# A change to a kernel

A Trainium2 kernel in Tile for eight cores. Each change is traced through the code before it is run; then its result is given, and at the end why.

## The inputs

From the reference program:

~~~python
D_MODEL = 1024
BATCH = 1
SEQ = 1024
DEPTH = 1
CHUNK = 128
GM_GROUPS = 8
GM_WIDTH = 512
GM_GROUP_DIM = GM_WIDTH // GM_GROUPS
N_HEADS = 8
N_KV_HEADS = 2
HEAD_DIM = 64
Q_PER_KV = N_HEADS // N_KV_HEADS
Q_WIDTH = N_HEADS * HEAD_DIM
KV_WIDTH = N_KV_HEADS * HEAD_DIM
WINDOW = 128
BLOCK = 128
N_BRANCH = 2
D_FF = ((-(-8 * D_MODEL // 3) + 255) // 256) * 256
IN_WIDTH = 2 * GM_WIDTH + Q_WIDTH + 2 * KV_WIDTH + N_BRANCH * D_MODEL
N_MOD = 6
EPS = 1e-6
NEG_INF = -1e30
kernel_name = "hybrid_gmlp_swa_alibi_adaln_encoder"
_drawn_inputs = setup_float32
def setup_float32(seed: int = 0) -> dict:
    key = jax.random.key(0)
    ks = jax.random.split(key, 20)
    f32 = jnp.float32
    def nrm(k, shape, scale):
        return jax.random.normal(k, shape, f32) * scale
    def gain(k, shape):
        return 1.0 + 0.02 * jax.random.normal(k, shape, f32)
    L, D = DEPTH, D_MODEL
    return {
        "x": nrm(ks[0], (BATCH, SEQ, D), 1.0),
        "c": nrm(ks[1], (BATCH, D), 1.0),
        "w_ada": nrm(ks[2], (L, D, N_MOD * D), 0.5 * D ** -0.5),
        "b_ada": nrm(ks[3], (L, N_MOD * D), 0.02),
        "norm1_g": gain(ks[4], (L, D)),
        "w_in": nrm(ks[5], (L, D, IN_WIDTH), D ** -0.5),
        "gm_v_g": gain(ks[6], (L, GM_WIDTH)),
        "gm_w_s": nrm(ks[7], (L, GM_GROUPS, CHUNK, CHUNK), CHUNK ** -0.5),
        "gm_b_s": gain(ks[8], (L, GM_GROUPS, CHUNK)),
        "q_norm_g": gain(ks[9], (L, HEAD_DIM)),
        "k_norm_g": gain(ks[10], (L, HEAD_DIM)),
        "attn_sink": nrm(ks[11], (L, N_HEADS), 0.5),
        "w_a": nrm(ks[12], (L, GM_WIDTH, D), GM_WIDTH ** -0.5),
        "w_b": nrm(ks[13], (L, Q_WIDTH, D), Q_WIDTH ** -0.5),
        "w_o": nrm(ks[14], (L, D, D), D ** -0.5),
        "norm2_g": gain(ks[15], (L, D)),
        "w_ffn_in": nrm(ks[16], (L, D, 2 * D_FF), D ** -0.5),
        "w_ffn_out": nrm(ks[17], (L, D_FF, D), D_FF ** -0.5),
    }
def setup_float32(seed=0):
    import zlib
    import numpy as np
    out = dict(_drawn_inputs(seed))
    spreads = {}
    factors = {'b_ada': 2.792,
     'norm1_g': 8.0,
     'gm_v_g': 8.0,
     'gm_b_s': 8.0,
     'q_norm_g': 8.0,
     'k_norm_g': 8.0,
     'attn_sink': 8.0,
     'norm2_g': 8.0}
    for name, (base, spread) in spreads.items():
        noise = np.random.default_rng([zlib.crc32(name.encode()), seed]).standard_normal(out[name].shape)
        drawn = base * np.exp(spread * noise) if base else spread * noise
        out[name] = __import__('jax').numpy.asarray(drawn.astype(out[name].dtype))
    for name, factor in factors.items():
        out[name] = (out[name] * factor).astype(out[name].dtype)
    return out
def setup_inputs():
    return {k: jnp.asarray(v).astype(jnp.bfloat16) for k, v in setup_float32(0).items()}
~~~

## The kernel

This version passes the check below. Parts that the changes do not touch are left out, as marked.

~~~python
import numpy as np
import ml_dtypes
import concourse.bass as bass
import concourse.tile as tile
from concourse import mybir
from concourse.masks import make_identity
from concourse.replica_groups import logical_to_physical_core_id as l2p
from concourse.libnrt import get_dma_mask_from_physical, CoreAddress
F32 = mybir.dt.float32
BF = mybir.dt.bfloat16
ALU = mybir.AluOpType
AF = mybir.ActivationFunctionType
ET = mybir.EngineType
MUL, ADD, MIN, POW = ALU.mult, ALU.add, ALU.min, ALU.pow
EPS = 1e-6
NFT = 11
PIECES = ((0, 0, 256), (0, 256, 256), (1, 0, 256), (1, 256, 256))
def input_shard_spec():
    return {
        "x": (None, ("core_a", "core_b"), None),
        "c": (None, ("core_a", "core_b", "hbm")),
        "w_ada": (None, ("core_a", "core_b", "hbm"), None),
        "gm_v_g": (None, "hbm"),
        "gm_w_s": (None, "hbm", None, None),
        "gm_b_s": (None, "hbm", None),
        "attn_sink": (None, "hbm"),
        "w_a": (None, None, "hbm"),
        "w_b": (None, None, "hbm"),
        "w_o": (None, "hbm", None),
        "w_ffn_out": (None, "hbm", None),
    }
def route(arm, dst_rank):
    base = arm.logical - arm.logical % 8
    to = l2p(base + dst_rank, arm.node_id_4)
    a = CoreAddress.from_physical(to)
    return dict(pid=a.pnc, routing_id=a.rid, dma_engine_mask=get_dma_mask_from_physical(arm.pa.phys, to))
def bias_table():
    tab = np.zeros((8, 128, 768), np.float32)
# ... lines 39 to 50 left out
def kernel(tc, ins, outs):
    nc = tc.nc
    V, S, G, PE, SP = nc.vector, nc.scalar, nc.gpsimd, nc.tensor, nc.sync
# ... lines 54 to 56 left out
    def after(d, other):
        tc.add_manual_dep(d.ins, other.ins.name, mybir.DependencyInfo(mybir.DependencyClass.Sync, mybir.DependencyReason.DATA), reason="queue depth")
    def load(dst, src, depth=3, dep=None):
        d = SP.dma_start(out=dst, in_=src)
        if dep is not None:
            after(d, dep)
        elif depth and len(loads) >= depth:
            after(d, loads[-depth])
        loads.append(d)
        return d
    def small(dst, src):
        SP.dma_start(out=dst, in_=src)
    with tc.sbuf_pool(name="sb", bufs=1) as sb, tc.sbuf_pool(name="wk", bufs=2) as wk, \
            tc.psum_pool(name="ps", bufs=8) as pp, \
            tc.manual_schedule(engines={ET.PE, ET.DVE, ET.Activation, ET.Pool, ET.SP}):
        def T(name, shape, dt=BF, on=None):
            return sb.tile(shape, dt, name=name, tag=on or name)
        def bank(shape, dt=F32):
            return pp.tile(shape, dt, name="bank", tag="bank")
        cs = T("cs", [128, 1]); ada1 = T("ada1", [128, 2048]); ada2 = T("ada2", [128, 4096])
        xs = T("xs", [128, 2, 1024])
        wqkv = T("wqkv", [128, 8, 384]); wv = T("wv", [128, 8, 256]); wu = T("wu", [128, 8, 256])
        wga = T("wga", [128, 8, 512]); wgb = T("wgb", [128, 8, 512])
        ws = T("ws", [128, 4, 128]); wsT = T("wsT", [128, 4, 128])
        base = T("base", [128, 768]); bias = T("bias", [128, 4, 768])
        wa = T("wa", [128, 4, 512]); wb = T("wb", [128, 4, 512]); wo = T("wo", [128, 4, 1024])
        wfi = [T(f"wfi{c}", [128, 2, 8, 512]) for c in range(2)]
        wfos = []
        pack = T("pack", [64, 128]); packq = T("packq", [2, 128]); sink = T("sink", [128, 4]); vgain = T("vgain", [128, 256])
        bsb = T("bsb", [128, 2, 128])
        all1 = T("all1", [128, 8, 16], F32); all2 = T("all2", [128, 8, 32], F32)
        kv = T("kv", [128, 4, 192])
        svx = T("svx", [128, 2], F32); svr = T("svr", [128, 2], F32)
        ina = T("ina", [128, 2, 2, 128]); inb = T("inb", [128, 2, 2, 128])
        inar = T("inar", [128, 2, 2, 128]); inbr = T("inbr", [128, 2, 2, 128])
        prx = T("prx", [128, 2, 8, 128])
        erx = T("erx", [128, 2, 512])
        gat = [T(f"gat{q}", [128, 8, n]) for q, (blk, c0, n) in enumerate(PIECES)]
        xT = T("xT", [128, 2, 8, 128]); hT = T("hT", [128, 8, 256])
        w_ada = ins["w_ada"][0]
        small(cs[:], ins["c"][0, :].unsqueeze(1))
        S.dma_start(out=xs[:, 0, :], in_=ins["x"][0, 0:128, :])
        S.dma_start(out=ada1[:], in_=w_ada[:, 0:2048])
        S.dma_start(out=xs[:, 1, :], in_=ins["x"][0, 128:256, :])
        rows = [(pack[0:48, :], ins["b_ada"][0, :].rearrange("(k p) -> k p", p=128))]
        for i, nm in enumerate(("norm1_g", "norm2_g")):
            rows.append((pack[48 + 8 * i:56 + 8 * i, :], ins[nm][0, :].rearrange("(k p) -> k p", p=128)))
        late = []
        for i, nm in enumerate(("q_norm_g", "k_norm_g")):
            late.append((packq[i:i + 1, :].rearrange("p (d n) -> p d n", d=2), ins[nm][0:1, :].unsqueeze(1).to_broadcast([1, 2, 64])))
        late.append((sink[:], ins["attn_sink"][0, :].partition_broadcast(128)))
        pid = SP.partition_id()
        h = pid % 2
        w_in = ins["w_in"][0].rearrange("(k p) n -> p k n", p=128)
        load(wqkv[:, 0:4, 0:256], w_in[:, 0:4, bass.ds(1024 + h * 256, 256)], depth=0)
        def load_kv(k0, dep=None):
            for j in (0, 1):
                load(wqkv[:, k0:k0 + 4, 256 + j * 64:320 + j * 64], w_in[:, k0:k0 + 4, bass.ds(1536 + j * 128 + h * 64, 64)], depth=0, dep=dep)
        load_kv(0)
        warm = T("warm", [128, 512])
# ... lines 117 to 122 left out
        V.memset(oneb[:], 1.0)
        nhalf = T("nhalf", [128, 12], F32)
        V.memset(nhalf[:], -0.5)
        idf = T("idf", [128, 128], F32); idb = T("idb", [128, 128])
        make_identity(nc, idf[:])
        for dst, src in rows:
            G.dma_start(out=dst, in_=src)
        V.tensor_copy(idb[:], idf[:])
        tiny = T("tiny", [128, 1], F32)
        S.activation(tiny[:], nhalf[:, 0:1], AF.Gelu_apprx_tanh)
        wt = bank([128, 512])
        def heat(n):
            for _ in range(n):
                PE.matmul(wt[:], warm[:, 0:128], warm[:], start=True, stop=True)
        heat(8)
        with tc.collective(replica_groups=[list(range(8))], sems=20,
                           shared_outs=[t[:] for t in (all1, all2, svr, inar, inbr, prx, erx, *gat)] + [kv[:, 0, :], kv[:, 3, :]]) as cc:
            sem = list(cc.sems)
            hp = G.partition_id() % 2
            nsem = [0]
            def newsem():
                nsem[0] += 1
                return sem[nsem[0] - 1]
            def p2p(*pairs, wait=True):
                ss = [newsem() for _ in pairs]
                for arm in tc.SwitchCoreId([ET.Pool], n=128):
                    for (dst, src), s in zip(pairs, ss):
                        cc.remote_dma(dst, src, remote_sem=s, **route(arm, arm.logical % 8 ^ 1))
                def got():
                    for (dst, src), s in zip(pairs, ss):
                        cc.wait_inc(s, 16, acquire=[dst])
                return got() if wait else got
            def hops(arm, src_rank):
                return bin(get_dma_mask_from_physical(l2p(arm.logical - arm.logical % 8 + src_rank, arm.node_id_4), arm.pa.phys)).count("1")
            th = T("th", [128, 1], F32); thc = T("thc", [128, 1], F32); cb = T("cb", [128, 1])
            S.activation(th[:], cs[:], AF.Tanh, scale=0.5)
            V.tensor_scalar(thc[:], th[:], 0.5, 0.5, MUL, ADD)
            V.tensor_tensor(cb[:], thc[:], cs[:], MUL)
            xh = T("xh", [128, 2, 1024])
            ss = T("ssx", [128, 2, 2], F32); sm = T("smx", [128, 2], F32); rs = T("rsx", [128, 2], F32)
            def sumsq(i):
                S.activation(xh[:, i, 0:512], xs[:, i, 0:512], AF.Square, scale=1.0 / 32, accum_out=ss[:, i, 0:1])
                V.tensor_tensor_reduce(xh[:, i, 512:1024], xs[:, i, 512:1024], xs[:, i, 512:1024], 1.0 / 1024, EPS, MUL, ADD, accum_out=ss[:, i, 1:2])
            def rstd(i):
                V.tensor_tensor(sm[:, i:i + 1], ss[:, i, 0:1], ss[:, i, 1:2], ADD)
                G.tensor_tensor(rs[:, i:i + 1], sm[:, i:i + 1], nhalf[:, 0:1], POW)
            xr = [bank([128, 8, 128], BF) for _ in range(2)]
            xp = [bank([128, 8, 128], BF) for _ in range(2)]
            def xtrans(dst, src, i):
                for k in range(8):
                    PE.transpose(dst[i][:, k, :], src[:, i, k * 128:k * 128 + 128], idb[:])
            def gemv(w, n):
                m = bank([128, n])
                for j in range(n):
                    PE.matmul(m[:, j:j + 1], w[:, j * 128:j * 128 + 128], cb[:], start=True, stop=True)
                return m
            def spread(m, every, n, name):
                part = T("gm" + name, [128, n], F32)
                d = V.tensor_copy(part[:], m[:])
                sm_ = newsem()
                inc = cc.remote_dma_broadcast_einops(every[:], part[:], remote_sem=sm_, repeat="R p f -> S p R f")
                return d, lambda: cc.wait_inc(sm_, inc, acquire=[every[:]])
            def gather_mod(every, n, bias_, name):
                t = T("md" + name, [128, n], F32)
                V.tensor_reduce(t[:], every[:].rearrange("p r f -> p f r"), mybir.AxisListType.X, ADD)
                V.tensor_tensor(t[:], t[:], bias_, ADD)
                return t
            def xnorm(i):
                V.tensor_scalar(xh[:, i, :], xs[:, i, :], rs[:, i:i + 1], None, MUL)
            sumsq(0)
            rstd(0)
            xtrans(xr, xs, 0)
            xnorm(0)
            m1 = gemv(ada1, 16)
            sent1, got1 = spread(m1, all1, 16, "1")
            sumsq(1)
            for dst, src in late:
                S.dma_start(out=dst, in_=src)
            rstd(1)
            xtrans(xp, xh, 0)
            xtrans(xr, xs, 1)
            pk = bank([128, 64], BF)
            PE.transpose(pk[:], pack[:], idb[0:64, 0:64])
            vec = T("vec", [128, 64], F32)
            V.tensor_copy(vec[:], pk[:])
            for c in (8, 32):
                V.tensor_scalar(vec[:, c:c + 8], vec[:, c:c + 8], 1.0, None, ADD)
            got1()
            load(wqkv[:, 4:8, 0:256], w_in[:, 4:8, bass.ds(1024 + h * 256, 256)], dep=sent1)
            load_kv(4)
            load(base[:], tab[bass.ds(pid * 128, 128), :], depth=0)
            load(wv[:, 0:4, :], w_in[:, 0:4, bass.ds(512 + h * 256, 256)], depth=0)
            load(wv[:, 4:8, :], w_in[:, 4:8, bass.ds(512 + h * 256, 256)])
            load(wu[:, 0:4, :], w_in[:, 0:4, bass.ds(h * 256, 256)])
            load(wu[:, 4:8, :], w_in[:, 4:8, bass.ds(h * 256, 256)])
            smalls = []
            smalls.append((vgain[:], ins["gm_v_g"][0, :].partition_broadcast(128)))
            for par in (0, 1):
                smalls.append((bsb[par * 64:par * 64 + 64, :, :], ins["gm_b_s"][0].rearrange("(gp par) t -> par gp t", par=2)[par].partition_broadcast(64)))
            for w, col in ((wga, 1792), (wgb, 2816)):
                for k0 in (0, 2, 4, 6):
                    load(w[:, k0:k0 + 2, :], w_in[:, k0:k0 + 2, bass.ds(col + h * 512, 512)])
                    if smalls:
                        small(*smalls.pop(0))
# ... lines 227 to 230 left out
            for w, nm in ((wa, "w_a"), (wb, "w_b")):
                r = ins[nm][0]
                load(w[:, 0:2, :], r[bass.ds(h * 256, 256), :].rearrange("(k p) n -> p k n", p=128))
                load(w[:, 2:4, :], r[bass.ds(256 - h * 256, 256), :].rearrange("(k p) n -> p k n", p=128))
            for k in range(4):
                load(wo[:, k, :], ins["w_o"][0, k * 128:k * 128 + 128, :])
            w_fi = ins["w_ffn_in"][0].rearrange("(k p) n -> p k n", p=128)
            fi = lambda gu, c: w_fi[:, :, bass.ds(h * 1408 + gu * 2816 + c * 512, 512 if c < 2 else 384)]
            def load_fi(c):
                for k0 in (0, 2, 4, 6):
                    for gu in (0, 1):
                        load(wfi[c][:, gu, k0:k0 + 2, :], fi(gu, c)[:, k0:k0 + 2, :])
            def load_fi2():
                for gu, on in enumerate(("ada2", "wqkv")):
                    w = T(f"wfi2{gu}", [128, 8, 384], on=on)
                    wfi2.append(w)
                    for k0, k1 in ((0, 3), (3, 6), (6, 8)):
                        load(w[:, k0:k1, :], fi(gu, 2)[:, k0:k1, :])
            wfi2 = []
            def load_fo():
                places = ((0, 2, "xs"), (2, 2, "xh"), (4, 2, "ada1"), (6, 2, "wv"), (8, 2, "wu"), (10, 1, "hT"))
                ws_ = [T(f"wfo{f0}", [128, nf, 1024], on=on) for f0, nf, on in places]
                for c0, off in ((512, 512 - h * 512), (0, h * 512)):
                    for w, (f0, nf, on) in zip(ws_, places):
                        src = ins["w_ffn_out"][0, f0 * 128:(f0 + nf) * 128, :].rearrange("(f p) n -> p f n", p=128)
                        load(w[:, :, c0:c0 + 512], src[:, :, bass.ds(off, 512)])
                for w, (f0, nf, on) in zip(ws_, places):
                    wfos.extend(w[:, f, :] for f in range(nf))
            load_fi(0)
            load_fi(1)
            md1 = gather_mod(all1, 16, vec[:, 0:16], "1")
            sh1 = md1[:, 0:8]
            a1 = T("a1", [128, 8], F32)
            xnorm(1)
            V.tensor_tensor(a1[:], md1[:, 8:16], vec[:, 48:56], MUL)
            heat(2)
            xtrans(xp, xh, 1)
            for k in range(8):
                for i in range(2):
                    if i == 0:
                        V.tensor_scalar(hT[:, k, 0:128], xp[0][:, k, :], a1[:, k:k + 1], sh1[:, k:k + 1], MUL, ADD)
                    else:
                        S.activation(hT[:, k, 128:256], xp[1][:, k, :], AF.Identity, bias=sh1[:, k:k + 1], scale=a1[:, k:k + 1])
            A = [bank([128, 384]) for _ in range(2)]
            VP = bank([128, 2, 256])
            def z_mm(out_, k, i, w):
                PE.matmul(out_, hT[:, k, i * 128:i * 128 + 128], w, start=k == 0, stop=k == 7)
            for k, i in [(0, 0), (1, 0)] + [(k + 2 * (1 - i), i) for k in range(6) for i in (1, 0)] + [(6, 1), (7, 1)]:
                z_mm(A[i][:], k, i, wqkv[:, k, :])
            uT = T("uT", [128, 2, 256])
            up = bank([128, 2, 256])
            qk = T("qk", [128, 2, 6, 64])
            ssk = T("ssk", [128, 2], F32); rk = T("rk", [128, 2], F32)
            ssq = T("ssq", [128, 2, 4], F32); rq = T("rq", [128, 2, 4], F32)
            gv = T("gv", [128, 2, 256]); vh = T("vh", [128, 2, 256])
            sqk = wk.tile([128, 2, 64], F32, name="sqk", bufs=1)
            sqq = [wk.tile([128, 4, 64], F32, name="sqq") for _ in range(2)]
            for i in range(2):
                S.activation(sqk[:, i, :], A[i][:, 256:320], AF.Square, scale=0.125, accum_out=ssk[:, i:i + 1])
            for i in range(2):
                S.activation(sqq[i][:], A[i][:, 0:256], AF.Square, scale=0.125)
            for i in range(2):
                S.activation(kv[:, 1 + i, 128:192], A[i][:, 320:384], AF.Copy)
# ... lines 294 to 327 left out
            for arm in tc.SwitchCoreId([ET.Pool], n=128):
                r = arm.logical % 8
                cc.remote_dma(kv[:, 3, :], kv[:, 1, :], remote_sem=sh, **route(arm, (r + 6) % 8))
                cc.remote_dma(kv[:, 0, :], kv[:, 2, :], remote_sem=sh, **route(arm, (r + 2) % 8))
                cc.wait_inc(sh, hops(arm, (r + 6) % 8) + hops(arm, (r + 2) % 8), acquire=[kv[:, 0, :], kv[:, 3, :]])
            S.activation(gv[:], VP[:], AF.Gelu_apprx_tanh)
            def vss(i):
                V.tensor_tensor_reduce(vh[:, i, :], gv[:, i, :], gv[:, i, :], 1.0, 0.0, MUL, ADD, accum_out=svx[:, i:i + 1])
            qT = T("qT", [128, 2, 2, 128])
            tq = bank([128, 2, 2, 128], BF)
            def qmul(i):
                V.tensor_tensor(qk[:, i, 0:4, :], A[i][:, 0:256].rearrange("p (a b) -> p a b", b=64), rq[:, i, :].unsqueeze(2).to_broadcast([128, 4, 64]), MUL)
            def qtrans(i):
                for hh in range(2):
                    PE.transpose(tq[:, i, hh, :], qk[:, i, 2 * hh:2 * hh + 2, :].rearrange("p a b -> p (a b)"), idb[:])
            def qevac(i):
                V.tensor_scalar(qT[:, i, :, :], tq[:, i, :, :], gqk[:, 0:1], None, MUL)
# ... lines 345 to 352 left out
            vss(1)
            got_sv = p2p((svr[:], svx[:]), wait=False)
            qmul(1)
            S.activation(uT[:], up[:], AF.Gelu_apprx_tanh)
# ... lines 357 to 359 left out
            def gate_mm(s, blk, gp=None, ts=range(4)):
                w = (wga, wgb)[s]
                gp = gp or bank([128, 4, 128])
                for t in ts:
                    for k in range(8):
                        PE.matmul(gp[:, t, :], w[:, k, t * 128:t * 128 + 128], hT[:, k, blk * 128:blk * 128 + 128], start=k == 0, stop=k == 7)
                return gp
            def gate(s, blk, gp=None, t0=0):
                S.activation(tg[s][:, blk, t0:4, :], (gp or gate_mm(s, blk))[:, t0:4, :], AF.Tanh, scale=0.5)
# ... lines 369 to 373 left out
            def logit(i, j):
                L = bank([128, 384])
                p0 = (j % 2) * 64
                PE.matmul(L[:], qT[p0:p0 + 64, i, j // 2, :], kv[p0:p0 + 64, i:i + 3, 0:128], start=True, stop=True)
                Ls[i, j] = L
            def smax(i, j):
                V.tensor_tensor_reduce(l2[j][:, 0:384], Ls[i, j][:], bias[:, j, i * 384:i * 384 + 384], 1.0, nsink[:, j:j + 1], ADD, MIN, accum_out=mn[:, i, j:j + 1])
                S.activation(pr[:, i, j, :], l2[j][:], AF.Exp, bias=mn[:, i, j:j + 1], scale=-1.0, accum_out=den[:, i, j:j + 1])
            def sdiv(i, j):
                V.reciprocal(rd[:, i, j:j + 1], den[:, i, j:j + 1])
                V.tensor_scalar(pr[:, i, j, 0:384], pr[:, i, j, 0:384], rd[:, i, j:j + 1], None, MUL)
            def ptrans(i):
                tps = []
                for hh in range(2):
                    tp = bank([128, 2, 3, 128], BF)
                    for jj in range(2):
                        for kb in range(3):
                            PE.transpose(tp[:, jj, kb, :], pr[:, i, 2 * hh + jj, kb * 128:kb * 128 + 128], idb[:])
                    tps.append(tp)
                return tps
            def pevac(i, hh, tps, eng):
                dst = pT[:, i, :, 2 * hh:2 * hh + 2, :].rearrange("p k j q -> p j k q")
                if eng is V:
                    V.tensor_copy(dst, tps[hh][:])
                else:
                    S.activation(dst, tps[hh][:], AF.Copy)
            def av_mm(i):
                O = bank([128, 2, 128])
                for par in range(2):
                    for kb in range(3):
                        PE.matmul(O[par * 64:par * 64 + 64, :, :], kv[:, i + kb, 128:192], pT[:, i, kb, par::2, :], start=kb == 0, stop=kb == 2)
                return O
            def av_send(i, O):
                V.tensor_copy(inb[:, i, :, :], O[:])
                return p2p((inbr[:, i, :, :], inb[:, i, :, :]), wait=False)
            ma = T("ma", [128, 2, 4, 128])
            mT = T("mT", [128, 2, 4, 128])
            def merge_mm(s, blk, t0, n):
                w, own, rcv = ((wa, ina, inar), (wb, inb, inbr))[s]
                ab = bank([128, n, 128])
                for t in range(n):
                    for k in range(4):
                        rhs = own[:, blk, k, :] if k < 2 else rcv[:, blk, k - 2, :]
                        PE.matmul(ab[:, t, :], w[:, k, (t0 + t) * 128:(t0 + t + 1) * 128], rhs, start=k == 0, stop=k == 3)
                return ab
            def merge_v(s, blk, t0, n, ab):
                dst = (ma, mT)[s][:, blk, t0:t0 + n, :]
                V.scalar_tensor_tensor(dst, tg[s][:, blk, t0:t0 + n, :], 1.0, ab[:], ADD, MUL)
                if s == 1:
                    V.tensor_tensor(dst, dst, ma[:, blk, t0:t0 + n, :], ADD)
            def merge(s, blk):
                n = 4 if s == 0 else 2
                for t0 in range(0, 4, n):
                    merge_v(s, blk, t0, n, merge_mm(s, blk, t0, n))
# ... lines 428 to 447 left out
            M = bank([128, 2, 2, 128])
# ... lines 449 to 454 left out
            mix = wk.tile([128, 2, 2, 128], F32, name="mix", bufs=1)
# ... lines 456 to 459 left out
            sdiv(0, 1)
            got_ina = p2p((inar[:], ina[:]), wait=False)
            sdiv(0, 2)
            sdiv(0, 3)
# ... lines 464 to 471 left out
            smax(1, 1)
            _, got2 = spread(m2, all2, 32, "2")
            got_ina()
            smax(1, 2)
            sdiv(1, 0)
            gp11 = gate_mm(1, 1, ts=(0, 1))
            S.activation(tg[1][:, 1, 0:2, :], gp11[:, 0:2, :], AF.Tanh, scale=0.5)
            O = av_mm(0)
            smax(1, 3)
            got_b0 = av_send(0, O)
            got2()
            sdiv(1, 1)
            sdiv(1, 2)
            sdiv(1, 3)
            merge(0, 0)
            tps = ptrans(1)
            pevac(1, 0, tps, V)
            pevac(1, 1, tps, S)
            merge(0, 1)
            md2 = gather_mod(all2, 32, vec[:, 16:48], "2")
            gt1h = T("gt1h", [128, 8], F32); a2 = T("a2", [128, 8], F32); gsel = T("gsel", [128, 4], F32)
            sh2 = md2[:, 8:16]
            V.tensor_scalar(gt1h[:], md2[:, 0:8], 0.5, None, MUL)
            V.tensor_tensor(a2[:], md2[:, 16:24], vec[:, 56:64], MUL)
            got_b0()
            merge_v(1, 0, 0, 2, merge_mm(1, 0, 0, 2))
            O = av_mm(1)
            got_b1 = av_send(1, O)
            merge_v(1, 0, 2, 2, merge_mm(1, 0, 2, 2))
            got_b1()
            load_fi2()
            load_fo()
            ptx = T("ptx", [128, 2, 8, 128])
            x1 = T("x1", [128, 2, 8, 128], on="wga")
            xa = T("xa", [128, 2, 8, 129], on="pr")
            hx = T("hx", [128, 2, 8, 129], on="pT")
            x1b = T("x1b", [128, 2, 4, 128])
            for blk in range(2):
                V.tensor_copy(hx[:, blk, :, 128], sh2)
                V.tensor_copy(xa[:, blk, :, 128], sh2)
            def wout(blk):
                po = [bank([128, 4, 128]) for _ in range(2)]
                for k0 in (0, 2):
                    for half in range(2):
                        for d in range(4):
                            for k in (k0, k0 + 1):
                                PE.matmul(po[half][:, d, :], wo[:, k, (half * 4 + d) * 128:(half * 4 + d + 1) * 128], mT[:, blk, k, :], start=k == 0 and d == 0, stop=k == 3 and d == 3)
                return po
            def wpost(blk, po):
                V.tensor_tensor(ptx[:, blk, 0:4, :], po[0][:], gt1h[:, 0:4].unsqueeze(2).to_broadcast([128, 4, 128]), MUL)
                for d in range(4, 8):
                    S.activation(ptx[:, blk, d, :], po[1][:, d - 4, :], AF.Copy, scale=gt1h[:, d:d + 1])
                p2p(*[(prx[:, blk, hf * 4:hf * 4 + 4, :], ptx[:, blk, hf * 4:hf * 4 + 4, :]) for hf in range(2)])
            rst = [T(f"rst{b}", [128, 128], F32) for b in range(2)]
            sq1s = []
            lo, hi = slice(0, 4), slice(4, 8)
            def xadd(blk, sl):
                V.tensor_tensor(x1[:, blk, sl, :], ptx[:, blk, sl, :], xT[:, blk, sl, :], ADD)
            def xsum(blk, sl):
                V.tensor_tensor(x1[:, blk, sl, :], x1[:, blk, sl, :], prx[:, blk, sl, :], ADD)
            def xa_s(blk):
                for d in range(4, 8):
                    S.activation(xa[:, blk, d, 0:128], x1[:, blk, d, :], AF.Copy, scale=a2[:, d:d + 1])
            def xa_v(blk):
                V.tensor_tensor(xa[:, blk, lo, 0:128], x1[:, blk, lo, :], a2[:, lo].unsqueeze(2).to_broadcast([128, 4, 128]), MUL)
            def square(blk):
                sq1 = wk.tile([128, 8, 128], BF, name="sq1")
                sq1s.append(sq1)
                S.activation(sq1[:], x1[:, blk, :, :], AF.Square)
            def own_cols(blk):
                G.tensor_copy(x1b[:, blk, :, :], x1[:, blk, bass.ds(hp * 4, 4), :])
            def stats(blk):
                st = bank([128, 1])
                for d in range(8):
                    PE.matmul(st[:], sq1s[blk][:, d, :], ones[:], start=d == 0, stop=d == 7)
                ms = wk.tile([128, 1], F32, name="ms2"); r2 = wk.tile([128, 1], F32, name="r2")
                V.tensor_scalar(ms[:], st[:], 1.0 / 1024, EPS, MUL, ADD)
                G.tensor_tensor(r2[:], ms[:], nhalf[:, 0:1], POW)
                return r2
            def spread_rows(blk, r2):
                dg = wk.tile([128, 128], F32, name="dg")
                V.tensor_scalar(dg[:], idf[:], r2[:, 0:1], None, MUL)
                rp = bank([128, 128])
                PE.matmul(rp[:], onesf[:], dg[:], start=True, stop=True)
                return rp
            def norm(blk, sl):
                V.tensor_tensor(hx[:, blk, sl, 0:128], xa[:, blk, sl, 0:128], rst[blk][:].unsqueeze(1).to_broadcast([128, 4, 128]), MUL)
            act = T("act", [128, 2, NFT, 128], on="bias")
            def ffn_in(blk, p, raw=False):
                gu = bank([128, 2, 129])
                for s in range(2):
                    w = wfi[p // 4][:, s, :, :] if p < 8 else wfi2[s]
                    for k in range(8):
                        PE.matmul(gu[:, s, :], w[:, k, (p % 4) * 128:(p % 4) * 128 + 128], (xa if raw else hx)[:, blk, k, :], start=k == 0, stop=k == 7)
                return gu
            todo = []
            def finish(keep=0):
                while len(todo) > keep:
                    blk, p, u, bu, sg = todo.pop(0)
                    V.scalar_tensor_tensor(act[:, blk, p, :], u, bu, sg[:], ADD, MUL)
            def ffn_act(blk, p, gu, raw=False):
                bg = wk.tile([128, 1], F32, name="bg", bufs=4)
                sg = wk.tile([128, 128], F32, name="sg", bufs=4)
                V.tensor_copy(bg[:], gu[:, 0, 128:129])
                g, u = gu[:, 0, 0:128], gu[:, 1, 0:128]
                if raw:
                    gr = wk.tile([128, 2, 128], F32, name="gr", bufs=3)
                    V.tensor_tensor(gr[:], gu[:, :, 0:128], rst[blk][:].unsqueeze(1).to_broadcast([128, 2, 128]), MUL)
                    g, u = gr[:, 0, :], gr[:, 1, :]
                S.activation(sg[:], g, AF.Silu, bias=bg[:, 0:1])
                todo.append((blk, p, u, gu[:, 1, 128:129], sg))
                finish(1)
            def residual(blk):
                tx = bank([128, 4, 128], BF)
                for d in range(4):
                    PE.transpose(tx[:, d, :], x1b[:, blk, d, :], idb[:])
                S.activation(x1t[:, blk, :], tx[:].rearrange("p a b -> p (a b)"), AF.Copy)
            def mm(blk, c0, n):
                op = bank([128, n])
                for f in range(NFT):
                    PE.matmul(op[:], act[:, blk, f, :], wfos[f][:, c0:c0 + n], start=f == 0, stop=f == NFT - 1)
                return op
            def ffn_out_other(blk):
                for c0 in (0, 256):
                    op = mm(blk, 512 + c0, 256)
                    S.activation(etx[:, blk, c0:c0 + 256], op[:], AF.Copy)
                    p2p((erx[:, blk, c0:c0 + 256], etx[:, blk, c0:c0 + 256]))
            def ffn_out_own(blk):
                bs = wk.tile([128, 512], F32, name="bs", bufs=1)
                for c0 in (0, 256):
                    sl = slice(c0, c0 + 256)
                    V.tensor_tensor(bs[:, sl], erx[:, blk, sl], gt2[:, sl], MUL)
                    V.tensor_tensor(bs[:, sl], bs[:, sl], x1t[:, blk, sl], ADD)
                for q, (b, c0, n) in enumerate(PIECES):
                    if b != blk:
                        continue
                    op = mm(blk, c0, n)
                    tm = wk.tile([128, 256], F32, name="tm")
                    V.tensor_tensor(tm[:, 0:n], op[:], gt2[:, c0:c0 + n], MUL)
                    V.tensor_tensor(gat[q][:, 0, :], tm[:, 0:n], bs[:, c0:c0 + n], ADD)
                mine = [(q, newsem()) for q, (b, c0, n) in enumerate(PIECES) if b == blk]
                for arm in tc.SwitchCoreId([ET.Pool], n=128):
                    r = arm.logical % 8
                    for q, s in mine:
                        if r:
                            cc.remote_dma(gat[q][:, r, :], gat[q][:, 0, :], remote_sem=s, **route(arm, 0))
                        else:
                            cc.wait_inc(s, sum(hops(arm, o) for o in range(1, 8)), acquire=[gat[q][:, 1:8, :]])
                for q, s in mine:
                    b, c0, n = PIECES[q]
                    dst = out[0].rearrange("(a b p) (hh c) -> b p a hh c", b=2, p=128, hh=2)[blk][:, :, :, c0:c0 + n]
                    src = gat[q][:].rearrange("p (a hh) c -> p a hh c", hh=2)
                    for hh in range(2):
                        SP.dma_start(out=dst[:, :, hh, :], in_=src[:, :, hh, :], cond=pid < 1)
            wpost(0, wout(0))
            merge_v(1, 1, 0, 2, merge_mm(1, 1, 0, 2))
            xadd(0, lo)
            gate(1, 1, gate_mm(1, 1, gp11, (2, 3)), 2)
            S.activation(tiny[:], nhalf[:, 0:1], AF.Silu)
            xadd(0, hi)
            merge_v(1, 1, 2, 2, merge_mm(1, 1, 2, 2))
            xsum(0, hi)
            xa_s(0)
            xsum(0, lo)
            xa_v(0)
            wpost(1, wout(1))
            square(0)
            own_cols(0)
            x1t = T("x1t", [128, 2, 512], on="tga")
            etx = T("etx", [128, 2, 512], on="tgb")
            gt2 = T("gt2", [128, 512], F32, on="mT")
            gd = T("gd", [128, 4, 128], on="base")
            xadd(1, lo)
            xadd(1, hi)
            raw = {}
            for p in (0, 1):
                raw[0, p] = ffn_in(0, p, True)
            r2 = stats(0)
            xsum(1, hi)
            raw[0, 2] = ffn_in(0, 2, True)
            rp = spread_rows(0, r2)
            xa_s(1)
            S.activation(rst[0][:], rp[:], AF.Copy)
            xsum(1, lo)
            xa_v(1)
            square(1)
            raw[0, 3] = ffn_in(0, 3, True)
            residual(0)
            own_cols(1)
            for p in (0, 1):
                raw[1, p] = ffn_in(1, p, True)
            for p in (0, 1, 2):
                ffn_act(0, p, raw[0, p], True)
            r2 = stats(1)
            norm(0, lo)
            raw[1, 2] = ffn_in(1, 2, True)
            rp = spread_rows(1, r2)
            S.activation(rst[1][:], rp[:], AF.Copy)
            norm(0, hi)
            ffn_act(0, 3, raw[0, 3], True)
            G.tensor_copy(gsel[:], md2[:, bass.ds(hp * 4 + 24, 4)])
            raw[1, 3] = ffn_in(1, 3, True)
            for p in range(4):
                ffn_act(1, p, raw[1, p], True)
                ffn_act(0, p + 4, ffn_in(0, p + 4))
                if p == 1:
                    norm(1, lo)
                    norm(1, hi)
            for p in range(4, 8):
                ffn_act(1, p, ffn_in(1, p))
                V.tensor_scalar(gd[:, p - 4, :], idb[:], gsel[:, p - 4:p - 3], None, MUL)
            residual(1)
            for p in range(8, NFT):
                ffn_act(0, p, ffn_in(0, p))
            gb = bank([128, 4, 128])
            PE.matmul(gb[:], oneb[:], gd[:], start=True, stop=True)
            S.activation(gt2[:], gb[:].rearrange("p a b -> p (a b)"), AF.Copy)
            gu = ffn_in(1, 8)
            finish()
            ffn_out_other(0)
# ... lines 692 to 699 left out
~~~

## The check

Each version is built for the chip and then run in the instruction-level simulator with its race detector on. The run must end, and the outputs must be finite and agree with the reference within bounds. A version can fail by a data race, a semaphore race, a deadlock, NaN or inf, wrong values, a read of memory that it has not written, or a refusal by the build. The simulator fills memory that was never written with NaN and refuses most reads of bytes that still belong to an earlier tile. Tile gives a tile its slot at its first write; tiles of one tag take their slots in the order in which the code first writes them, while other ready work may be reordered; a deadlock over slots is found when the kernel is built. The race detector takes semaphore waits and drains, with what follows from them, as order. Queue order serves between TensorE's matmuls and transposes, except in the row-tile case below; on another engine it does not order a compute instruction's write after an earlier compute instruction's read, whatever the distance. It also counts as data races, when nothing orders them, two engines on one PSUM bank and 32-partition quadrant, reads included; two matmuls from different row tiles of one tiling mode into one bank and quadrant; and two Pool instructions in which different Q7 cores both read or both write the same 16 partitions, the cores being counted from each operand's start partition. A wait on an engine's compute instruction covers its earlier compute instructions. Most reads of SBUF or PSUM bytes last written under another tensor's name are refused, padding included.

## Change 1, to the kernel above

~~~diff
--- before.py
+++ after.py
@@ -14,7 +14,7 @@
 MUL, ADD, MIN, POW = ALU.mult, ALU.add, ALU.min, ALU.pow
 EPS = 1e-6
 NFT = 11
-PIECES = ((0, 0, 256), (0, 256, 256), (1, 0, 256), (1, 256, 256))
+PIECES = ((0, 0, 2), (0, 2, 2), (1, 0, 1), (1, 1, 1), (1, 2, 1), (1, 3, 1))
 def input_shard_spec():
     return {
         "x": (None, ("core_a", "core_b"), None),
@@ -91,7 +91,7 @@
         inar = T("inar", [128, 2, 2, 128]); inbr = T("inbr", [128, 2, 2, 128])
         prx = T("prx", [128, 2, 8, 128])
         erx = T("erx", [128, 2, 512])
-        gat = [T(f"gat{q}", [128, 8, n]) for q, (blk, c0, n) in enumerate(PIECES)]
+        gat = [T(f"gat{q}", [128, 4, n, 2, 128]) for q, (blk, g0, n) in enumerate(PIECES)]
         xT = T("xT", [128, 2, 8, 128]); hT = T("hT", [128, 8, 256])
         w_ada = ins["w_ada"][0]
         small(cs[:], ins["c"][0, :].unsqueeze(1))
@@ -135,10 +135,11 @@
             for _ in range(n):
                 PE.matmul(wt[:], warm[:, 0:128], warm[:], start=True, stop=True)
         heat(8)
-        with tc.collective(replica_groups=[list(range(8))], sems=20,
+        with tc.collective(replica_groups=[list(range(8))], sems=22,
                            shared_outs=[t[:] for t in (all1, all2, svr, inar, inbr, prx, erx, *gat)] + [kv[:, 0, :], kv[:, 3, :]]) as cc:
             sem = list(cc.sems)
             hp = G.partition_id() % 2
+            hq = PE.partition_id() % 2
             nsem = [0]
             def newsem():
                 nsem[0] += 1
@@ -167,12 +168,14 @@
                 V.tensor_tensor(sm[:, i:i + 1], ss[:, i, 0:1], ss[:, i, 1:2], ADD)
                 G.tensor_tensor(rs[:, i:i + 1], sm[:, i:i + 1], nhalf[:, 0:1], POW)
             xr = [bank([128, 8, 128], BF) for _ in range(2)]
-            xp = [bank([128, 8, 128], BF) for _ in range(2)]
+            xp = bank([128, 8, 128], BF)
+            xq = [bank([128, 4, 128]) for _ in range(2)]
+            dgx = T("dgx", [128, 128])
             def xtrans(dst, src, i):
                 for k in range(8):
-                    PE.transpose(dst[i][:, k, :], src[:, i, k * 128:k * 128 + 128], idb[:])
-            def gemv(w, n):
-                m = bank([128, n])
+                    PE.transpose(dst[:, k, :], src[:, i, k * 128:k * 128 + 128], idb[:])
+            def gemv(w, n, m=None):
+                m = m or bank([128, n])
                 for j in range(n):
                     PE.matmul(m[:, j:j + 1], w[:, j * 128:j * 128 + 128], cb[:], start=True, stop=True)
                 return m
@@ -191,19 +194,20 @@
                 V.tensor_scalar(xh[:, i, :], xs[:, i, :], rs[:, i:i + 1], None, MUL)
             sumsq(0)
             rstd(0)
-            xtrans(xr, xs, 0)
+            xtrans(xr[0], xs, 0)
             xnorm(0)
-            m1 = gemv(ada1, 16)
+            m1 = gemv(ada1, 16, wt[:, 0:16])
             sent1, got1 = spread(m1, all1, 16, "1")
             sumsq(1)
             for dst, src in late:
                 S.dma_start(out=dst, in_=src)
-            rstd(1)
+            vec = T("vec", [128, 64], F32)
+            V.tensor_tensor(sm[:, 1:2], ss[:, 1, 0:1], ss[:, 1, 1:2], ADD)
+            G.tensor_tensor(rs[:, 1:2], sm[:, 1:2], nhalf[:, 0:1], POW)
             xtrans(xp, xh, 0)
-            xtrans(xr, xs, 1)
             pk = bank([128, 64], BF)
             PE.transpose(pk[:], pack[:], idb[0:64, 0:64])
-            vec = T("vec", [128, 64], F32)
+            xtrans(xr[1], xs, 1)
             V.tensor_copy(vec[:], pk[:])
             for c in (8, 32):
                 V.tensor_scalar(vec[:, c:c + 8], vec[:, c:c + 8], 1.0, None, ADD)
@@ -249,28 +253,29 @@
             wfi2 = []
             def load_fo():
                 places = ((0, 2, "xs"), (2, 2, "xh"), (4, 2, "ada1"), (6, 2, "wv"), (8, 2, "wu"), (10, 1, "hT"))
-                ws_ = [T(f"wfo{f0}", [128, nf, 1024], on=on) for f0, nf, on in places]
-                for c0, off in ((512, 512 - h * 512), (0, h * 512)):
-                    for w, (f0, nf, on) in zip(ws_, places):
-                        src = ins["w_ffn_out"][0, f0 * 128:(f0 + nf) * 128, :].rearrange("(f p) n -> p f n", p=128)
-                        load(w[:, :, c0:c0 + 512], src[:, :, bass.ds(off, 512)])
-                for w, (f0, nf, on) in zip(ws_, places):
-                    wfos.extend(w[:, f, :] for f in range(nf))
+                for half in range(2):
+                    for i, (f0, nf, on) in enumerate(places):
+                        if half == 0:
+                            w = T(f"wfo{f0}", [128, 2, nf, 512], on=on)
+                            wfos.extend((w, f) for f in range(nf))
+                        w = wfos[f0][0]
+                        src = ins["w_ffn_out"][0, f0 * 128:(f0 + nf) * 128, half * 512:half * 512 + 512]
+                        load(w[:, half, :, :], src.rearrange("(f p) n -> p f n", p=128))
             load_fi(0)
             load_fi(1)
+            V.tensor_scalar(dgx[:], idb[:], rs[:, 1:2], None, MUL)
             md1 = gather_mod(all1, 16, vec[:, 0:16], "1")
             sh1 = md1[:, 0:8]
             a1 = T("a1", [128, 8], F32)
-            xnorm(1)
             V.tensor_tensor(a1[:], md1[:, 8:16], vec[:, 48:56], MUL)
             heat(2)
-            xtrans(xp, xh, 1)
             for k in range(8):
-                for i in range(2):
-                    if i == 0:
-                        V.tensor_scalar(hT[:, k, 0:128], xp[0][:, k, :], a1[:, k:k + 1], sh1[:, k:k + 1], MUL, ADD)
-                    else:
-                        S.activation(hT[:, k, 128:256], xp[1][:, k, :], AF.Identity, bias=sh1[:, k:k + 1], scale=a1[:, k:k + 1])
+                PE.matmul(xq[k // 4][:, k % 4, :], xs[:, 1, k * 128:k * 128 + 128], dgx[:], start=True, stop=True)
+            for k in range(8):
+                V.tensor_scalar(hT[:, k, 0:128], xp[:, k, :], a1[:, k:k + 1], sh1[:, k:k + 1], MUL, ADD)
+                if k < 7:
+                    S.activation(hT[:, k, 128:256], xq[k // 4][:, k % 4, :], AF.Identity, bias=sh1[:, k:k + 1], scale=a1[:, k:k + 1])
+            V.tensor_scalar(hT[:, 7, 128:256], xq[1][:, 3, :], a1[:, 7:8], sh1[:, 7:8], MUL, ADD)
             A = [bank([128, 384]) for _ in range(2)]
             VP = bank([128, 2, 256])
             def z_mm(out_, k, i, w):
@@ -488,17 +493,17 @@
             pevac(1, 0, tps, V)
             pevac(1, 1, tps, S)
             merge(0, 1)
-            md2 = gather_mod(all2, 32, vec[:, 16:48], "2")
-            gt1h = T("gt1h", [128, 8], F32); a2 = T("a2", [128, 8], F32); gsel = T("gsel", [128, 4], F32)
-            sh2 = md2[:, 8:16]
-            V.tensor_scalar(gt1h[:], md2[:, 0:8], 0.5, None, MUL)
-            V.tensor_tensor(a2[:], md2[:, 16:24], vec[:, 56:64], MUL)
             got_b0()
             merge_v(1, 0, 0, 2, merge_mm(1, 0, 0, 2))
             O = av_mm(1)
             got_b1 = av_send(1, O)
             merge_v(1, 0, 2, 2, merge_mm(1, 0, 2, 2))
             got_b1()
+            md2 = gather_mod(all2, 32, vec[:, 16:48], "2")
+            gt1h = T("gt1h", [128, 8], F32); a2 = T("a2", [128, 8], F32); gsel = T("gsel", [128, 4], F32)
+            sh2 = md2[:, 8:16]
+            V.tensor_scalar(gt1h[:], md2[:, 0:8], 0.5, None, MUL)
+            V.tensor_tensor(a2[:], md2[:, 16:24], vec[:, 56:64], MUL)
             load_fi2()
             load_fo()
             ptx = T("ptx", [128, 2, 8, 128])
@@ -539,7 +544,7 @@
                 sq1s.append(sq1)
                 S.activation(sq1[:], x1[:, blk, :, :], AF.Square)
             def own_cols(blk):
-                G.tensor_copy(x1b[:, blk, :, :], x1[:, blk, bass.ds(hp * 4, 4), :])
+                G.tensor_copy(x1b[:, blk, :, :].unsqueeze(1), x1[:, blk, :, :].rearrange("p (g hh) t -> p hh g t", hh=2)[:, bass.ds(hp, 1), :, :])
             def stats(blk):
                 st = bank([128, 1])
                 for d in range(8):
@@ -586,43 +591,39 @@
                 for d in range(4):
                     PE.transpose(tx[:, d, :], x1b[:, blk, d, :], idb[:])
                 S.activation(x1t[:, blk, :], tx[:].rearrange("p a b -> p (a b)"), AF.Copy)
-            def mm(blk, c0, n):
-                op = bank([128, n])
+            def mm(blk, g0, n, side, add=None):
+                op = bank([128, n * 128])
                 for f in range(NFT):
-                    PE.matmul(op[:], act[:, blk, f, :], wfos[f][:, c0:c0 + n], start=f == 0, stop=f == NFT - 1)
+                    w, j = wfos[f]
+                    cols = w[:, g0 // 2, j, :].rearrange("p (g hh c) -> p hh g c", g=2, hh=2)[:, bass.ds(side, 1), g0 % 2:g0 % 2 + n, :]
+                    PE.matmul(op[:], act[:, blk, f, :], cols, start=f == 0, stop=f == NFT - 1 and add is None)
+                if add is not None:
+                    PE.matmul(op[:], idb[:], add, start=False, stop=True)
                 return op
             def ffn_out_other(blk):
-                for c0 in (0, 256):
-                    op = mm(blk, 512 + c0, 256)
-                    S.activation(etx[:, blk, c0:c0 + 256], op[:], AF.Copy)
-                    p2p((erx[:, blk, c0:c0 + 256], etx[:, blk, c0:c0 + 256]))
+                for g0 in (0, 2):
+                    op = mm(blk, g0, 2, 1 - hq)
+                    sl = slice(g0 * 128, g0 * 128 + 256)
+                    S.activation(etx[:, blk, sl], op[:], AF.Copy)
+                    p2p((erx[:, blk, sl], etx[:, blk, sl]))
             def ffn_out_own(blk):
-                bs = wk.tile([128, 512], F32, name="bs", bufs=1)
-                for c0 in (0, 256):
-                    sl = slice(c0, c0 + 256)
-                    V.tensor_tensor(bs[:, sl], erx[:, blk, sl], gt2[:, sl], MUL)
-                    V.tensor_tensor(bs[:, sl], bs[:, sl], x1t[:, blk, sl], ADD)
-                for q, (b, c0, n) in enumerate(PIECES):
-                    if b != blk:
-                        continue
-                    op = mm(blk, c0, n)
+                mine = [(q, newsem(), g0, n) for q, (b, g0, n) in enumerate(PIECES) if b == blk]
+                for q, s, g0, n in mine:
+                    sl = slice(g0 * 128, (g0 + n) * 128)
+                    op = mm(blk, g0, n, hq, erx[:, blk, sl])
                     tm = wk.tile([128, 256], F32, name="tm")
-                    V.tensor_tensor(tm[:, 0:n], op[:], gt2[:, c0:c0 + n], MUL)
-                    V.tensor_tensor(gat[q][:, 0, :], tm[:, 0:n], bs[:, c0:c0 + n], ADD)
-                mine = [(q, newsem()) for q, (b, c0, n) in enumerate(PIECES) if b == blk]
+                    V.tensor_tensor(tm[:, 0:n * 128], op[:], gt2[:, sl], MUL)
+                    V.tensor_tensor(gat[q][:, 0, :, 0, :], tm[:, 0:n * 128].rearrange("p (g c) -> p g c", c=128), x1t[:, blk, sl].rearrange("p (g c) -> p g c", c=128), ADD)
                 for arm in tc.SwitchCoreId([ET.Pool], n=128):
                     r = arm.logical % 8
-                    for q, s in mine:
+                    for q, s, g0, n in mine:
                         if r:
-                            cc.remote_dma(gat[q][:, r, :], gat[q][:, 0, :], remote_sem=s, **route(arm, 0))
+                            cc.remote_dma(gat[q][:, r // 2, :, r % 2, :], gat[q][:, 0, :, 0, :], remote_sem=s, **route(arm, 0))
                         else:
-                            cc.wait_inc(s, sum(hops(arm, o) for o in range(1, 8)), acquire=[gat[q][:, 1:8, :]])
-                for q, s in mine:
-                    b, c0, n = PIECES[q]
-                    dst = out[0].rearrange("(a b p) (hh c) -> b p a hh c", b=2, p=128, hh=2)[blk][:, :, :, c0:c0 + n]
-                    src = gat[q][:].rearrange("p (a hh) c -> p a hh c", hh=2)
-                    for hh in range(2):
-                        SP.dma_start(out=dst[:, :, hh, :], in_=src[:, :, hh, :], cond=pid < 1)
+                            cc.wait_inc(s, sum(hops(arm, o) for o in range(1, 8)), acquire=[gat[q][:]])
+                for q, s, g0, n in mine:
+                    dst = out[0].rearrange("(a b p) c -> b p a c", b=2, p=128)[blk][:, :, g0 * 256:(g0 + n) * 256]
+                    SP.dma_start(out=dst, in_=gat[q][:].rearrange("p a j hh c -> p a (j hh c)"), cond=pid < 1)
             wpost(0, wout(0))
             merge_v(1, 1, 0, 2, merge_mm(1, 1, 0, 2))
             xadd(0, lo)
@@ -642,14 +643,14 @@
             gt2 = T("gt2", [128, 512], F32, on="mT")
             gd = T("gd", [128, 4, 128], on="base")
             xadd(1, lo)
-            xadd(1, hi)
             raw = {}
             for p in (0, 1):
                 raw[0, p] = ffn_in(0, p, True)
             r2 = stats(0)
-            xsum(1, hi)
+            xadd(1, hi)
             raw[0, 2] = ffn_in(0, 2, True)
             rp = spread_rows(0, r2)
+            xsum(1, hi)
             xa_s(1)
             S.activation(rst[0][:], rp[:], AF.Copy)
             xsum(1, lo)
@@ -665,12 +666,12 @@
             r2 = stats(1)
             norm(0, lo)
             raw[1, 2] = ffn_in(1, 2, True)
+            raw[1, 3] = ffn_in(1, 3, True)
             rp = spread_rows(1, r2)
             S.activation(rst[1][:], rp[:], AF.Copy)
             norm(0, hi)
             ffn_act(0, 3, raw[0, 3], True)
-            G.tensor_copy(gsel[:], md2[:, bass.ds(hp * 4 + 24, 4)])
-            raw[1, 3] = ffn_in(1, 3, True)
+            G.tensor_copy(gsel[:].unsqueeze(1), md2[:, 24:32].rearrange("p (g hh) -> p hh g", hh=2)[:, bass.ds(hp, 1), :])
             for p in range(4):
                 ffn_act(1, p, raw[1, p], True)
                 ffn_act(0, p + 4, ffn_in(0, p + 4))
~~~

### Trace

1. Inventory.
- `PIECES`: 4 entries in columns become 6 in 128-column groups (g0, n).
- `gat[q]`: `[128, 4, n, 2, 128]`.
- `sems` 20 to 22; new `hq` on PE.
- `xp` becomes one bank; `xq` (two fp32 banks) and `dgx` (SBUF) are new; `xtrans` takes a tile; `gemv` takes an optional target.
- Prologue: first gemv into `wt[:, 0:16]`, `rstd(1)` written out, `pk` ahead of `xr[1]`.
- `load_fo`: tiles `[128, 2, nf, 512]`, natural column order.
- Block 1 of `hT`: matmuls with `dgx` replace `xnorm(1)` and a transpose.
- `md2` group moves below `got_b1()`.
- `own_cols`, `gsel`: stride-2 selection by `hp`.
- `mm`, `ffn_out_other`, `ffn_out_own`: `cols` by register, `erx` added on PE, new gather and store.
- `xadd(1, hi)`, `xsum(1, hi)`, `raw[1, 3]` change place.

2. Semaphores. Is 22 enough? Printed `newsem` calls: two spreads 2, `svr` 1, `ina` 1, `inb` 2, `wpost` 2 x 2 = 4, `ffn_out_other` 2 x 2 = 4, pieces 6, and `sh`, used in print and created in left-out lines, 1: total 21. Before, the same sum was 19 of 20. Pieces rise by 2 and `sems` by 2, so the margin is unchanged.

3. gemv into `wt`. `heat(8)` writes the bank, then gemv j = 0, 7, 15 writes one column each with `start=True`. Each clears bits, not data, and nothing accumulates. `V.tensor_copy(part[:], m[:])` reads columns 0:16, all written. Could `heat(2)` overwrite them first? It comes later in code on the same tile, so Tile puts a wait on the copy. `m or bank` tests an access pattern for truth; `gate` does the like with a tile. No printed line shows a length or truth rule that would make it false, and falling to the second branch would merely take a fresh bank.

4. PSUM slots in the prologue. First writes: `wt`, `xr[0]`, `xp`, `pk`, `xr[1]`, `xq[0]`, `xq[1]` = 7, `A[0]` = 8. `A[1]` is ninth: `pk` is released by `V.tensor_copy(vec[:], pk[:])`, queued well before. `VP` and `up` can take `xp` and `xq`, whose readers are the `hT` loops and depend on no later PE instruction. The count before was also 7 ahead of `A[0]`. No cycle.

5. `xq` values. `PE.matmul(xq[k // 4][:, k % 4, :], xs[:, 1, k*128..], dgx[:])`: stationary is [token, feature], moving is diag(rs), so out[feature, token] = xs[token, feature] * rs[token]. That is the transposed normalised row. k = 0 lands in `xq[0]` slot 0, k = 3 in slot 3, k = 7 in `xq[1]` slot 3. `dgx` holds rs rounded to bf16, at most about 0.4 percent common to a row; the old path rounded each product to bf16. Who writes `dgx` first? `V.tensor_scalar(dgx[:], idb[:], rs[:, 1:2], ...)`, after the Pool power. All 128 by 128 elements are written.

6. Is `xq[1]` read by two engines at once? Activation reads slots 0 to 2 (k = 4..6), and VectorE reads slot 3. The PSUM page of the Trainium skill makes concurrent reads of one bank and quadrant by two engines a collision. Tile serialises same-bank pairs of two engines within a tensor, so the last VectorE read waits for Activation's k = 6. Within `hT`, rows 0..6 of block 1 come from S and row 7 from V: all eight written before `z_mm` with i = 1.

7. `xh[:, 1, :]` now keeps only the squares from `sumsq(1)`. The printed code transposes only `xtrans(xp, xh, 0)` from it, so no stale value is read.

8. `load_fo`. half 0: i = 0 appends (w, 0), (w, 1) at wfos 0, 1; i = 2 at 4, 5; i = 5, f0 = 10, at 10. half 1 then finds `wfos[f0][0]`, right each time. Bytes: 2 x nf x 512 equals nf x 1024 elements. The `hT` slot waits for `gate_mm(1, 1, gp11, (2, 3))`, later in code; that matmul needs `wgb` and `hT`, neither loaded behind the blocked DMA. The place order within each half is as it was, so the SP queue blocks at the same load and then proceeds.

9. `mm`. `w[:, g0 // 2, j, :]` is 512 columns; viewed (g 2, hh 2, c 128), `ds(side, 1)` and `g0 % 2 : g0 % 2 + n`. For g0 = 0, n = 2: columns side*128 and 256 + side*128. For g0 = 3, n = 1: half 1, g = 1, global column 768 + side*128. Group g thus means column (2g + side)*128. Moving is [128, 1, n, 128] against out [128, n*128]: same element count, partition dim 0 only, and `logit` also pairs a 3-D moving operand with a 2-D output. The offset is an expression of PE's own `hq`; `1 - hq` has the form of SP's `512 - h * 512`. Legal as far as printed.

10. Added matmul `PE.matmul(op[:], idb[:], add, start=False, stop=True)`: the group's first matmul had `start=True`, columns all written, so it adds identity times `erx`, [token, column]. Who orders it after the delivery? `ffn_out_other`'s `p2p` waits with `acquire=[dst]` on exactly `erx[:, blk, sl]`; Tile orders PE behind it. Result (op + erx)*gt2 + x1t equals the removed `bs` arithmetic. Apart from `ffn_out_other(0)`, the call sites are in left-out lines, unchanged.

11. Do the column sets agree everywhere? `own_cols` selects d = 2g + hp into `x1b[:, :, g]`; `gsel` takes column 24 + 2g + hp; `gd` and `gt2` follow g; `erx` is sent by the partner with side 1 - h, the receiver's parity. All agree. Shapes are [128, 1, 4, 128] and [128, 1, 4] on both sides; GpSimd touches SBUF only.

12. Gather. Core r writes `gat[q][:, 0, :, 0, :]` and sends it to `[:, r // 2, :, r % 2, :]` of core 0: r = 1 to (0, 1), r = 7 to (3, 1), distinct. The wait sums `hops` over 1..7 on one semaphore per piece. Acquiring `gat[q][:]` includes core 0's own slot; does that lose the local write? It only makes the wait follow VectorE's write, which depends on no remote piece. The store flattens (j hh c) to columns g0*256 onward: (g0 + j)*256 + hh*128 + c, matching step 9. Pieces cover g 0..3 in each block.

13. FFN banks. Before `raw[1, 3]`: raw00..03, raw10..12, `st` of block 1. It is ninth; raw00 and raw01 are freed by `finish(1)` within `ffn_act(0, 1)` and `ffn_act(0, 2)`, queued before, and `st` by `ms`. Then `rp`: raw02, raw03, raw10..13 live, 7th. No deadlock. `xadd(1, hi)` still precedes `xsum(1, hi)`, and that precedes `xa_s(1)`.

14. `md2`: no printed use lies between its old and new place; `got2()` still precedes it. Space: `dgx` adds 256 bytes, `bs` drops 2048, `gat` stays 16 KiB.

15. Weighing. No fault was met. The riskiest new access is PE's register-offset read of `w` with the `erx` addition; the `acquire=[dst]` in `p2p` and the column match of steps 9 and 11 close it. What remains is whether the builder takes the new operand forms. The forecast is a pass.

Verdict before the run: it passes the check (chance of passing: 79 in 100).

### Result

The version was refused by the build.

~~~text
AssertionError: expected contiguous dims after the partition dim: ap=[[2048, 128], [256, 2], [1, 128]]
~~~

## Trying a fix

The build wants one contiguous run per partition. `gat[0]` is `[128, 4, 2, 2, 128]`: 4*2*2*128 = 2048 elements per partition, groups 2*128 = 256 apart. So `gat[q][:, 0, :, 0, :]` is exactly `[[2048, 128], [256, 2], [1, 128]]`, and the receiving view has the same steps. The new `gat` layout puts parity inside the group, which splits the `cc.remote_dma` operands; the old `gat[q][:, r, :]` was contiguous. Strided matmul operands, as in `logit`, built before, so `cols` is the unlikelier source. A repair must send contiguous blocks. One send per group `j` supplies them and keeps the single store; the wait must then count `n` sends per core. The widened acquire also covers core 0's locally written slot, so it is narrowed again to what the peers write.

~~~diff
--- before.py
+++ after.py
@@ -619,7 +619,8 @@
                     for q, s, g0, n in mine:
                         if r:
-                            cc.remote_dma(gat[q][:, r // 2, :, r % 2, :], gat[q][:, 0, :, 0, :], remote_sem=s, **route(arm, 0))
+                            for j in range(n):
+                                cc.remote_dma(gat[q][:, r // 2, j, r % 2, :], gat[q][:, 0, j, 0, :], remote_sem=s, **route(arm, 0))
                         else:
-                            cc.wait_inc(s, sum(hops(arm, o) for o in range(1, 8)), acquire=[gat[q][:]])
+                            cc.wait_inc(s, n * sum(hops(arm, o) for o in range(1, 8)), acquire=[gat[q][:, 1:4, :, :, :]] + [gat[q][:, 0, j, 1, :] for j in range(n)])
                 for q, s, g0, n in mine:
                     dst = out[0].rearrange("(a b p) c -> b p a c", b=2, p=128)[blk][:, :, g0 * 256:(g0 + n) * 256]
~~~

Every send now moves 128 adjacent elements per partition, so the assertion holds for n = 1 and n = 2. Two sends per core share a semaphore in block 0, and the wait counts both, as the `kv` exchange does with `sh`. No semaphore or byte is added. The acquired slots are the seven that peers fill, for each group. The remaining risk is a later refusal or race, such as the register-offset `cols` or the order of PSUM banks. Chance of passing: 76 in 100.

The patched version passed the check.

The pass confirms that the strided sends were the refused operands. The patch cures the fault, though it was not run on a chip. It keeps the new layout and the single store, and gives up the single send per piece in block 0. The narrowed `acquire` was not tested alone, so no need for it is proven. A core-major `gat` would also serve, with more store DMAs.

## Why change 1 failed

The rule that decides is the build's own, stated by its assertion: past the partition dim, the operand that it checks has to be one run. The message does not name the call. The run settles it, because `mm` was left as it was, and with the sends split the build went through. Before the change, the core index of `gat` stood directly before the columns, so every send was one run.

On a chip. The build refuses this version, so no program exists and nothing reaches a chip.

The trace in hindsight. Step 12 went wrong. It quoted "`gat[q][:, 0, :, 0, :]` and sends it to `[:, r // 2, :, r % 2, :]`" and checked only that the slots are distinct and the columns come out right. It never wrote down the strides of either operand, and so took for granted that `remote_dma` accepts them.

The other printed `remote_dma` and `p2p` operands, such as `kv[:, 3, :]`, `inbr[:, i, :, :]` and `erx[:, blk, sl]`, are all single runs per partition, so this send was the first of its form. Step 9 did examine the similarly strided `cols`, but for a matmul, and the patched version shows that it builds there.

Steps 10 and 12 also speak of a wait that itself orders things. `cc.wait_inc` by default executes nothing; this core's later accesses to the acquired buffers wait for the count. Step 10's conclusion holds, since PE's read of `erx` is such an access. Step 12's sentence that acquiring `gat[q][:]` "only makes the wait follow VectorE's write" is false: it would make core 0's later accesses to its own slot wait for the count as well, and the store, which also reads the peers' slots, waits for that count either way. That acquire is not what the patched version ran. The semaphore total of 21 and the `gat` size of 16 KiB recount correctly.

To carry over. When a change gives a buffer sent by `remote_dma` a new layout, write the step and count of each dim of both operands for every value of n, and check that what follows the partition dim is one contiguous run.
